# A change to a kernel

A Trainium2 kernel in raw Bass. Each change is traced through the code before it is run; then its result is given, and at the end why.

## The inputs

From the reference program:

~~~python
D_MODEL = 1024
BATCH = 1
SEQ = 256
DEPTH = 2
GRID_W = 64
CTX_LEN = 256
N_MIXERS = 2
N_ATTN_LAYERS = (DEPTH + N_MIXERS - 1) // N_MIXERS
N_LRU_LAYERS = DEPTH // N_MIXERS
HEAD_DIM = 64
N_HEADS = D_MODEL // HEAD_DIM
N_KV_HEADS = 4
GQA_GROUP = N_HEADS // N_KV_HEADS
WINDOW = 128
BLOCK = 128
ROPE_BASE = 10000.0
D_RNN = 1280
LRU_BLOCK_W = 256
N_LRU_BLOCKS = D_RNN // LRU_BLOCK_W
CONV_W = 4
CONV_LEFT = 2
LRU_C = 8.0
D_FF = 4 * D_MODEL
N_MOD = 6
EPS = 1e-6
NEG_INF = -1e30
DEPTH_2 = 1
N_Q_HEADS = 8
N_KV_HEADS_2 = 2
GQA_GROUP_2 = N_Q_HEADS // N_KV_HEADS_2
ATTN_W = N_Q_HEADS * HEAD_DIM
KV_W = N_KV_HEADS_2 * HEAD_DIM
Q_BLOCK = 128
ROPE_THETA = 10000.0
SSD_HEAD_DIM = 64
SSD_HEADS = 8
SSD_W = SSD_HEADS * SSD_HEAD_DIM
SSD_GROUPS = 2
HEADS_PER_GROUP = SSD_HEADS // SSD_GROUPS
D_STATE = 64
D_CONV = 7
CONV_CH = SSD_W + 2 * SSD_GROUPS * D_STATE
CHUNK = 128
SPLIT_SIZES = (ATTN_W, KV_W, KV_W, SSD_W, CONV_CH, 2 * SSD_HEADS, 2 * D_MODEL)
N_EXPERT_GROUPS = 4
def setup_inputs(seed=0):
    out = dict(first_inputs(seed))
    for name, value in second_inputs(seed + 1).items():
        if name != "x":
            out[name + "_2"] = value
    return out
def setup_inputs(seed=0):
    import zlib
    import numpy as np
    out = dict(_drawn_inputs(seed))
    spreads = {}
    factors = {'attn_sink': 8.0,
     'lru_conv_b': 2.769,
     'lru_b_a': 47.172,
     'lru_b_i': 23.423,
     'b_gate_2': 2.882,
     'q_norm_w_2': 8.0,
     'k_norm_w_2': 7.913,
     'conv_b_2': 3.245,
     'ssd_norm_w_2': 3.311,
     'b_router_group_2': 8.0,
     'b_router_expert_2': 20.876,
     'norm_ffn_w_2': 3.922}
    for name, (base, spread) in spreads.items():
        noise = np.random.default_rng([zlib.crc32(name.encode()), seed]).standard_normal(out[name].shape)
        drawn = base * np.exp(spread * noise) if base else spread * noise
        out[name] = __import__('jax').numpy.asarray(drawn.astype(out[name].dtype))
    for name, factor in factors.items():
        out[name] = (out[name] * factor).astype(out[name].dtype)
    return out
~~~

## The kernel

This version passes the check below. Parts that the changes do not touch are left out, as marked.

~~~python
import math
from contextlib import ExitStack
import numpy as np
import concourse.bass as bass
from concourse import mybir
from concourse.alu_op_type import AluOpType as ALU
ACT = mybir.ActivationFunctionType
F32 = mybir.dt.float32
F32R = mybir.dt.float32r
BF16 = mybir.dt.bfloat16
I32 = mybir.dt.int32
AX = mybir.AxisListType
ds = bass.ds
P = 128
D = 1024
KT = D // P
TX = 256
FF = 4096
HD = 64
# ... lines 20 to 22 left out
NSTAGE = 4
# ... lines 24 to 41 left out
        self.sem, self.psum = sem, psum
        self.uses = [0] * 8
        self.full = [0] * 8
        self.entry = {}
    def bank(self, key):
        return self.psum[self.entry[key]["b"]]
    def freed(self, key):
        e = self.entry[key]
        return f"bank{e['b']}_free", e["k"]
class Lane:
    def __init__(self, eng, name, plan):
        self.eng, self.name, self.plan, self.sem = eng, name, plan, plan.sem
# ... lines 54 to 63 left out
    def mark(self, name=None):
        name = name or self.name + "_step"
        c = self.count[name] = self.count.get(name, 0) + 1
        self.last = (name, Affine(c, self.per.get(name, 0), self.trips))
        return self.sem(name), 1
    def own(self):
        return self.at(*self.last)
    def bank_free(self, b):
        return self.at(f"bank{b}_free", Affine(self.plan.uses[b], self.uper.get(b, 0) if self.i is not None else 0))
    def take(self, key, b):
        k, per = self.plan.uses[b], self.uper.get(b, 0) if self.i is not None else 0
        self.plan.uses[b] += 1
        self.plan.entry[key] = {"b": b, "k": Affine(k + 1, per, self.trips)}
        return self.plan.psum[b]
    def fill(self, key):
        pair = self.mark(f"bank{self.plan.entry[key]['b']}_full")
        self.plan.entry[key]["full"] = self.last
        return pair
    def filled(self, key):
        return self.at(*self.plan.entry[key]["full"])
    def free(self, key):
        self.last = self.plan.freed(key)
        return self.sem(self.last[0]), 1
    def freed(self, key):
        return self.at(*self.plan.freed(key))
# ... lines 89 to 126 left out
def build(nc, x, c, ctx_in, c_ctx, ada_w, ada_b, norm_g, mlp_w1, mlp_w2, attn_w_qkv, attn_w_o, attn_sink,
          lru_w_in, lru_conv_w, lru_conv_b, lru_w_a, lru_b_a, lru_w_i, lru_b_i, lru_lam, lru_w_out,
          norm_mix_w_2, w_in_2, b_gate_2, q_norm_w_2, k_norm_w_2, w_attn_o_2, conv_w_2, conv_b_2,
# ... lines 130 to 132 left out
    with ExitStack() as stack:
        slab = {}
        def sb(name, shape, dt=F32):
            slab[name] = -(-nc.sbuf_base // 32) * 32
            return stack.enter_context(nc.sbuf_tensor(name, shape, dt))
        sems = {}
        def sem(name):
            if name not in sems:
                sems[name] = stack.enter_context(nc.semaphore(name))
            return sems[name]
        psum = [stack.enter_context(nc.psum_tensor(f"bank{b}", [P, 512], F32)) for b in range(8)]
        plan = Plan(sem, psum)
# ... lines 145 to 148 left out
        hhi = sb("act_hi", [P, KT, 512], F32R)
        hlo = sb("act_lo", [P, KT, 512], F32R)
        fhi = sb("ff_hi", [P, 4, 512], F32R)
        flo = sb("ff_lo", [P, 4, 512], F32R)
        RING_PAIRS = [(t, q) for q in (2, 3, 0, 1) for t in ("weights_hi", "weights_lo")]
        ada_in = [nc.alloc_sbuf_tensor_at(f"ada_rows_in{j}", [P, 2048], F32, offset=at)
                  for j, at in enumerate([slab["ff_hi"], slab["ff_lo"], slab["act_hi"], slab["act_hi"] + 8192,
# ... lines 156 to 162 stand in the diff
        ada_m = sb("ada_sums", [P, 512])
        params = sb("params", [P, 4, P])
        MC = sb("mod_cols", [P, 2, 6, KT, 2])
        ident = sb("ident", [P, P])
# ... lines 167 to 169 left out
        pick = sb("pick", [P, 8])
        colA = sb("col_scale", [P, KT, 2])
        colB = sb("col_shift", [P, KT, 2])
# ... lines 173 to 198 left out
        def alias(name, off, *shape):
            return nc.alloc_sbuf_tensor_at(name, [P, *shape], F32R, offset=slab["work"] + 4 * off)
# ... lines 201 to 205 left out
        def work(off, *shape):
            n = int(np.prod(shape))
            v = WORK[:, off:off + n]
            if len(shape) == 2:
                return v.rearrange("p (a b) -> p a b", a=shape[0])
            if len(shape) == 3:
                return v.rearrange("p (a b c) -> p a b c", a=shape[0], b=shape[1])
            return v
        ROWS = [
# ... lines 215 to 219 left out
            (1, 100, conv_b_2.rearrange("l (a b) -> (l a) b", b=P)),
            (2, 0, lru_conv_w.rearrange("l r (a b) -> (l r a) b", b=P)),
            (2, 40, lru_conv_b.rearrange("l (a b) -> (l a) b", b=P)),
# ... lines 223 to 233 stand in the diff
        def unit_of(kind, *args):
            if kind == "kn":
                w, k, n = args
# ... lines 237 to 253 left out
        def late(ln, u):
            return ln.i is None and TOTAL[0] and u >= first_expert_unit()
# ... lines 256 to 263 left out
        def load_unit(sp, unit):
# ... lines 265 to 267 left out
            if late(sp, u):
                before = u - len(expert_stage)
                if before < first_expert_unit():
                    before = u - NSTAGE if slot < NSTAGE else -1
                if before >= 0:
                    sp.eng.wait_ge(sem("lo_ready"), before + 1)
            elif u >= NSTAGE:
                sp.eng.wait_ge(*sp.at("lo_ready", Affine(u - NSTAGE + 1, per)))
            dims, src = unit
            dst = landing(sp, u)[:]
            if len(dims) == 2:
                dst = dst.rearrange("p (a b) -> p a b", a=dims[0])
                sp.eng.dma_start(dst, src).then_inc(sem(f"stage{slot}_full"), 16)
            else:
                assert u in GATE_UNITS
                dst = dst.rearrange("p (a b c) -> p a b c", a=dims[0], b=dims[1])
                for a in range(2):
                    sp.eng.dma_start(dst[:, a], src[:, a]).then_inc(sem(f"stage{slot}_full"), 16)
# ... lines 286 to 296 left out
        def split_hi(act, n=1):
            for _ in range(n):
                u, per = act.unit, unit_step(act)
                if act.i is None and u >= CAP.get("act", TOTAL[0] - 12 * NEXP):
                    return
                if u >= NRING:
                    act.eng.wait_ge(*act.at(USED, Affine(u - NRING + 1, per)))
                act.eng.wait_ge(*act.at(*landed(act, u)))
                act.eng.activation(whi[u % NRING][:], landing(act, u)[:], ACT.Copy).then_inc(sem("hi_ready"), 1)
                act.unit += 1
        def split_lo(dve, n=1):
            for _ in range(n):
                u, per = dve.unit, unit_step(dve)
                if dve.i is None and u >= CAP.get("dve", TOTAL[0] - 12 * NEXP):
                    return
                if u >= NRING:
                    dve.eng.wait_ge(*dve.at(USED, Affine(u - NRING + 1, per)))
                dve.eng.wait_ge(*dve.at("hi_ready", Affine(u + 1, per)))
                dve.eng.tensor_tensor(wlo[u % NRING][:], landing(dve, u)[:],
                                      whi[u % NRING][:].bitcast(F32), ALU.subtract).then_inc(sem("lo_ready"), 1)
                dve.unit += 1
# ... lines 318 to 339 left out
        def norm_at(tag, what, n):
            return sem(f"norm_{what}"), n + (NORMS.index(tag) if what == "col" else 0)
        PAIRS, SINGLES = [(0, 1), (2, 3)], [(0,), (1,)]
        PARTS = {"n0b": PAIRS, "n1": PAIRS, "n1b": SINGLES, "n2": SINGLES, "n3": SINGLES}
# ... lines 344 to 352 left out
        def part_cols(tag, part):
            tiles = PARTS[tag][part]
# ... lines 355 to 361 left out
        def turn_pe(pe, tag, part, xn_of):
            tiles = PARTS[tag][part]
            per = KT // len(TURN_BANKS[tag][part])
            for d in range(KT):
# ... lines 366 to 369 left out
                for j, tt in enumerate(tiles):
                    if d == 0:
                        pe.eng.wait_ge(*tile_at(tag, "xn", tt))
                    m = pe.eng.transpose(ps[:, j * P:(j + 1) * P], xn_of(tt)[:, d * P:(d + 1) * P], ident[:])
                m.then_inc(*pe.mark("turned_pe"))
        def turn_act(act, tag, part, shift):
            cols, who = part_cols(tag, part), part if len(PARTS[tag][part]) == 2 else 0
            per = KT // len(TURN_BANKS[tag][part])
            for d in range(KT):
# ... lines 379 to 381 left out
                if not shift:
                    act.eng.activation(hhi[:, d, cols], ps, ACT.Copy,
                                       scale=colA[:, d, 0:1]).then_inc(*act.mark("turned_hi"))
                    continue
                act.eng.activation(hhi[:, d, cols], ps, ACT.Identity, scale=colA[:, d, who:who + 1],
                                   bias=colB[:, d, who:who + 1]).then_inc(*act.mark())
                if d >= 2:
                    act.eng.wait_ge(*turned_at(tag, "lo", part, d - 2))
                act.eng.activation(tbuf[:, d % 2, cols], ps, ACT.Identity, scale=colA[:, d, who:who + 1],
                                   bias=colB[:, d, who:who + 1]).then_inc(*act.mark("turned_hi"))
        def turn_dve(dve, tag, part, shift):
            cols = part_cols(tag, part)
            per = KT // len(TURN_BANKS[tag][part])
            for d in range(KT):
                dve.eng.wait_ge(*turned_at(tag, "hi", part, d if shift else d - d % per + per - 1))
# ... lines 397 to 404 left out
        def y_stats_act(act, tt, halves, name):
            for n, (ready, src, junk) in enumerate(halves):
                act.eng.wait_ge(*ready)
                act.eng.activation(junk, src, ACT.Square, accum_out=cc[:, 2 * tt + n:2 * tt + n + 1]).then_inc(
                    *act.mark("tile_y_square" if len(halves) == 2 else None))
            act.eng.wait_ge(*act.own())
            bias = cc[:, 28:29]
            if len(halves) == 2:
                bias = cc[:, 29:30]
                act.eng.activation(bias, cc[:, 2 * tt:2 * tt + 1], ACT.Identity, scale=1.0 / D,
                                   bias=cc[:, 28:29]).then_inc(*act.mark())
                act.eng.wait_ge(*act.own())
            last = 2 * tt + len(halves) - 1
            act.eng.activation(cc[:, 8 + tt:9 + tt], cc[:, last:last + 1], ACT.Sqrt, scale=1.0 / D,
                               bias=bias).then_inc(*act.mark("tile_" + name))
        def x_stats_act(act, tt, ready, junk):
# ... lines 421 to 423 left out
            act.eng.activation(cc[:, 20 + tt:21 + tt], cc[:, 16 + tt:17 + tt], ACT.Sqrt, scale=1.0 / D,
                               bias=cc[:, 28:29]).then_inc(*act.mark("tile_x_root"))
# ... lines 426 to 432 left out
        def xn_dve(dve, tag, tt, xn):
# ... lines 434 to 436 left out
            dve.eng.tensor_scalar(xn, XC[:, tt, :], cc[:, 24 + tt:25 + tt], None, ALU.mult).then_inc(*dve.mark("tile_xn"))
        def norm_act(act, tag, tiles, xn, shift, src_ready=None):
            for n, tt in enumerate(tiles):
                if src_ready:
                    act.eng.wait_ge(*src_ready(n))
                act.eng.activation(xn[:, n, :], XC[:, tt, :], ACT.Square,
# ... lines 443 to 467 stand in the diff
            dve.eng.tensor_scalar(ss[:, 0:n], ss[:, 0:n], 1.0 / D, EPS, ALU.mult, ALU.add).then_inc(*dve.mark("norm_ms"))
            dve.eng.wait_ge(*dve.own())
            dve.eng.wait_ge(*norm_at(tag, "sd", 1))
            dve.eng.reciprocal(ss[:, 4:4 + n], rstd[:, 0:n]).then_inc(*dve.mark())
# ... lines 472 to 495 stand in the diff
            return sum(ada_buf(j) == ada_buf(p) for j in range(p + 1) if (j < 8) == (p < 8))
        def ada_full(p):
            return f"ada_in{ada_buf(p)}_full" if p < 8 else f"ada_in{ada_buf(p)}_sp_full"
        def ada_before(p):
            return max([j for j in range(p) if ada_buf(j) == ada_buf(p)], default=None)
        def ring_before(p):
            pair = RING_PAIRS[ada_buf(p) - 6][1]
            return max(u for u in range(12) if u % NRING // 2 == pair) + 1
# ... lines 504 to 513 stand in the diff
        def ada_pe(pe, bank, n=1):
            for _ in range(n):
                p = pe.ada
                if p >= 48:
                    return
                pair, k = p // 8, p % 8
                if k == 0:
                    if plan.uses[bank]:
                        pe.eng.wait_ge(*pe.bank_free(bank))
                    pe.take(("ada", pair), bank)
                pe.eng.wait_ge(sem(ada_full(p)), 16 * ada_fills(p))
                for q in range(4):
                    m = pe.eng.matmul(psum[bank][32 * q:32 * q + 32, :], adastat[:, k, :],
                                      ada_in[ada_buf(p)][:, q * 512:q * 512 + 512], start=k == 0, stop=k == 7,
                                      skip_group_check=True)
                m.then_inc(sem("ada_used"), 1)
                if k == 7:
                    plan.entry[("ada", pair)]["full"] = ("ada_used", p + 1)
                pe.ada += 1
        def ada_cols_pe(pe, pair, bank):
            pe.eng.wait_ge(*pe.bank_free(bank))
            ps = pe.take(("ada", pair, "cols"), bank)
            for j in range(4):
                m = pe.eng.matmul(ps[:, 8 * j:8 * j + 8], ada_m[:, j * P:(j + 1) * P], pick[:, :],
                                  start=True, stop=True)
            m.then_inc(*pe.fill(("ada", pair, "cols")))
        def ada_act(act, pair):
# ... lines 541 to 543 left out
            act.eng.activation(ada_m[:], plan.bank(("ada", pair))[:], ACT.Copy).then_inc(*act.free(("ada", pair)))
        def ada_dve(dve, pair):
# ... lines 546 to 549 left out
            bias = params[:, 0, layer * 48 + m0 * 8:layer * 48 + m0 * 8 + 16].rearrange("p (q j) -> p q j", q=4)
# ... lines 551 to 608 left out
        def mlp_act(act, tag, ntt, nsplit):
            T = ntt * P
            for m in range(4):
# ... lines 612 to 615 left out
                act.eng.activation(tbuf[:, m % 2, 0:T], ps[:, 0:T], ACT.Relu).then_inc(*act.free((tag, "h", m)))
                act.eng.wait_ge(*act.own())
                act.eng.activation(fhi[:, m, 0:T], tbuf[:, m % 2, 0:T], ACT.Square).then_inc(*act.mark(tag + "_m"))
                split_hi(act, nsplit)
            split_hi(act, 4)
        def mlp_dve(dve, tag, ntt, Y, nsplit):
            T = ntt * P
            for m in range(4):
# ... lines 624 to 627 left out
                dve.eng.tensor_tensor(flo[:, m, 0:T], tbuf[:, m % 2, 0:T],
                                      fhi[:, m, 0:T].bitcast(F32), ALU.subtract).then_inc(*dve.mark(tag + "_f"))
# ... lines 630 to 669 left out
        def hidden_dve(dve, group, idx, m, cols):
# ... lines 671 to 674 left out
            dve.eng.tensor_tensor(flo[:, m, cols], tbuf[:, m % 2, cols], fhi[:, m, cols].bitcast(F32),
                                  ALU.subtract).then_inc(*dve.mark("ff_lo"))
# ... lines 677 to 745 left out
        FOUR, TWO = [0, 1, 2, 3], [0, 1]
# ... lines 747 to 751 left out
        xn0 = work(0, 4, D)
        xn = work(6144, 4, D)
# ... lines 754 to 770 left out
        R, I, SUM, GT = work(0, 4, 512), work(2048, 4, 512), work(5120, 10, TX), work(7680, 10, TX)
# ... lines 772 to 791 left out
        def rt(n, *shape):
            v = WORK[:, 7680 + 32 * n:7680 + 32 * n + int(np.prod(shape))]
            if len(shape) == 2:
                return v.rearrange("p (a b) -> p a b", a=shape[0])
            if len(shape) == 3:
                return v.rearrange("p (a b c) -> p a b c", a=shape[0], b=shape[1])
# ... lines 798 to 811 left out
        def slots(b):
            return (hhi, hlo, slice(TX + P * b, TX + P * b + P)) if b < 2 else (G3H, G3L, slice(0, P))
# ... lines 814 to 818 left out
        def small_loads(e):
            for a, n, src in ((0, 64, q_norm_w_2[0:1, :]), (64, 64, k_norm_w_2[0:1, :]),
# ... lines 821 to 823 left out
                e.dma_start(small[:, a:a + n], src.to_broadcast([P, n])).then_inc(sem("smalls"), 16)
            e.dma_start(wdt[:], w_in_2[0].rearrange("(k p) n -> p k n", p=P)[:, :, 2048:2064]).then_inc(
                sem("w_small"), 16)
            e.dma_start(wrt[:, :, 0:4], w_router_group_2[0].rearrange("(k p) n -> p k n", p=P)).then_inc(
                sem("w_small"), 16)
# ... lines 829 to 834 stand in the diff
                    if n == 0 and kq == 3:
                        sp.eng.dma_start(rope[:].rearrange("p a b c -> p (a b c)"), rope_tables).then_inc(sem("tables"), 16)
                        sp.eng.dma_start(sink[:], attn_sink[0:1, :].to_broadcast([P, 16])).then_inc(sem("sinks"), 16)
            small_loads(sp.eng)
            for n in range(2):
                for kq in range(4):
                    if n == 1 and kq == 0:
                        ada_load(sp.eng, 8, 48)
                    load_unit(sp, unit_of("kn", attn_w_o[0], 2 * kq, slice(n * 512, n * 512 + 512)))
            def mlp_units(layer, group):
                for what in MLP_ORDER:
                    if what[0] == "h":
                        load_unit(sp, unit_of("m", mlp_w1[layer], ds(group * 512 + int(what[1]) * P, P)))
                    elif what[0] == "y":
# ... lines 849 to 914 left out
            12 * NEXP,
        ))
# ... lines 917 to 935 stand in the diff
                    for tt in range(4):
                        b = (n % 2) * 4 + tt
# ... lines 938 to 943 left out
                        for kk in range(2):
                            k = 2 * kq + kk
                            if n == 0 and tt == 0:
                                t.wait_ge(*norm_at("n0", "h", k + 1))
                            m = three(pe, psum[b][:], wh[:, kk, :], wl[:, kk, :], hhi[:, k, tok], hlo[:, k, tok],
                                      k == 0, k == KT - 1, False)
# ... lines 950 to 955 stand in the diff
                        t.wait_ge(*pe.bank_free((n % 2) * 4 + tt))
                    ps = pe.take(("turn", n, tt), (n % 2) * 4 + tt)
                    t.wait_ge(*pe.freed(("qkv", n, tt)))
                    for j in range(4 if n < 2 else 2):
                        m = t.transpose(ps[:, j * P:(j + 1) * P], tm[:, tt, j * P:(j + 1) * P], ident[:])
                    m.then_inc(*pe.fill(("turn", n, tt)))
# ... lines 962 to 967 left out
            def scores(h):
                j, c, a, qt = HALVES[h]
                if h == 0:
                    t.wait_ge(sem("const"), 3)
                    for n in range(3):
                        for tt in range(4):
                            t.wait_ge(*pe.freed(("turn", n, tt)))
# ... lines 975 to 1590 left out
                scatter(2, 0)
                scatter(2, 1)
        @block.scalar
# ... lines 1594 to 1612 stand in the diff
                    ps = plan.bank(("qkv", n, tt))
                    if n:
                        s.wait_ge(*act.filled(("turn", n - 1, tt)))
                    if n < 2:
                        o = tm[:, tt, :].rearrange("p (j h e) -> p h j e", j=4, h=2)
                        i = s.activation(o, ps[:].rearrange("p (h j e) -> p h j e", h=2, j=4), ACT.Copy)
                    else:
                        s.activation(tm[:, tt, 0:256], ps[:, 0:256], ACT.Copy).then_inc(*act.mark())
                        i = s.activation(V[:, tt, :, :], ps[:, 256:512].rearrange("p (g e) -> p g e", g=4), ACT.Copy)
                    i.then_inc(*act.free(("qkv", n, tt)))
                    split_hi(act, 2)
            def turned_x(n):
                for tt in (0, 1):
                    s.wait_ge(*act.filled(("turn", n, tt)))
                    ps = plan.bank(("turn", n, tt))
                    dst = qT[:, 4 * n:4 * n + 4, tt * P:(tt + 1) * P] if n < 2 else kT[:, :, tt * P:(tt + 1) * P]
                    w = 4 if n < 2 else 2
                    s.activation(dst, ps[:, 0:w * P].rearrange("p (a b) -> p a b", a=w), ACT.Copy).then_inc(*act.free(("turn", n, tt)))
# ... lines 1631 to 1635 left out
            for h in range(33):
                if h < 32:
# ... lines 1638 to 1642 left out
                    for i in range(2):
                        s.wait_ge(*act.filled(("S", h, i)))
                        ps = plan.bank(("S", h, i))
                        s.activation(prob[h % 3][:, i, 0:nk], ps[:, 0:nk], ACT.Exp, bias=sm[:, 0, at + i:at + i + 1],
                                     scale=HD ** -0.5,
# ... lines 1648 to 1650 left out
                if h:
                    a = HALVES[h - 1][2]
                    for n in range(len(key_tiles(HALVES[h - 1][3])) // 2):
# ... lines 1654 to 1657 left out
                        s.activation(pT[:, 2 * n:2 * n + 2, a, :], ps[:].rearrange("p (k t) -> p k t", k=2),
                                     ACT.Copy).then_inc(*act.free(("PT", h - 1, n)))
                if h in ADA_TURN:
                    ada_act(act, ADA_TURN[h])
                if h == 28:
                    s.wait_ge(sem("ada_used"), 32)
                    CAP["act"] = 14
                    split_hi(act, 2)
                if h == 31:
                    s.wait_ge(sem("lam_abs"), 1)
                    s.activation(scr[:, 1, 0:20], scr[:, 0, 0:20], ACT.Exp, scale=-1.0).then_inc(*act.mark("lam_exp"))
            spread_act(act, "g0a", rows_a, 2)
            s.wait_ge(sem("ada_used"), 48)
# ... lines 1671 to 1686 left out
            s.wait_ge(*norm_at("n0b", "col", 1))
# ... lines 1688 to 1720 left out
            s.wait_ge(*norm_at("n1", "col", 1))
# ... lines 1722 to 1734 left out
            def lru_a(n):
                for m in (0, 1):
# ... lines 1737 to 1741 left out
                    s.activation(U[n % 2][:, m, :], ps[:], ACT.Identity, scale=params[:, 2, 20 + c:21 + c],
                                 bias=params[:, 2, 40 + c:41 + c]).then_inc(*act.mark("tap0"))
# ... lines 1744 to 1746 left out
            def lru_b(n):
                if n:
                    s.wait_ge(sem("lru_sum"), 2 * n)
                for kind, dst, col in (("a", R, 50), ("i", I, 70)):
                    for md in range(4):
# ... lines 1752 to 1754 left out
                        s.activation(dst[:, md, :], ps[:], ACT.Sigmoid,
                                     bias=params[:, 2, col + c:col + c + 1]).then_inc(*act.free((kind, n, md)))
                s.wait_ge(*act.own())
                s.wait_ge(sem("coef"), 1)
                for md in range(4):
                    c = (md % 2) * 10 + 2 * n + md // 2
                    s.activation(A[:, md, :], R[:, md, :], ACT.Exp, scale=coef[:, c:c + 1]).then_inc(*act.mark())
# ... lines 1762 to 1839 left out
            def xbc_tap(m):
                s.wait_ge(*act.filled(("xbc", m)))
                ps = plan.bank(("xbc", m))
                s.activation(xbt(m), ps[:, 0:TX], ACT.Identity, scale=params[:, 3, 18 + m:19 + m],
                             bias=params[:, 1, 100 + m:101 + m]).then_inc(*act.mark("tap0_2"))
# ... lines 1845 to 1860 left out
            for b in range(5):
# ... lines 1862 to 1869 left out
                for hh in range(4):
                    s.wait_ge(*act.filled(("S2", b, hh // 2)))
                    ps = plan.bank(("S2", b, hh // 2))
                    i = s.activation(prob2[:, hh, :], ps[:, (hh % 2) * 256:(hh % 2) * 256 + 256], ACT.Exp,
                                     bias=sm[:, 0, hh:hh + 1], scale=HD ** -0.5, accum_out=sm[:, 1, hh:hh + 1])
# ... lines 1875 to 1879 left out
                if b == 0:
                    s.wait_ge(sem("dt_abs"), 1)
                    s.activation(scr[:, 1, 0:32], scr[:, 0, 0:32], ACT.Exp, scale=-1.0).then_inc(*act.mark())
# ... lines 1883 to 1893 left out
            for tt in TWO:
                s.wait_ge(*act.filled(("xs", tt)))
                ps = plan.bank(("xs", tt))
                s.activation(xs[:, tt, :], ps[:], ACT.Copy).then_inc(*act.free(("xs", tt)))
# ... lines 1898 to 1912 left out
            for d in range(4):
# ... lines 1914 to 1917 left out
                s.activation(tbuf[:, d % 2, 0:TX], ps[:, 0:TX], ACT.Copy,
                             scale=params[:, 1, 96 + d:97 + d]).then_inc(*act.free(("turns", d)))
            split_hi(act, 4)
            for d in range(KT):
# ... lines 1922 to 1926 left out
                s.activation(tbuf[:, d % 2, 0:TX], ps[:, 0:TX], ACT.Copy).then_inc(*act.free(("turnm", d)))
# ... lines 1928 to 1930 left out
            s.wait_ge(*norm_at("n3", "col", 1))
            for part in range(2):
                turn_act(act, "n3", part, False)
            for tt in TWO:
                s.activation(XNH[:, tt, :], xn0[:, tt, :], ACT.Copy).then_inc(*act.mark("xn_hi"))
# ... lines 1936 to 1938 left out
            for d in range(KT):
                s.wait_ge(*act.filled(("gather", d)))
                ps = plan.bank(("gather", d))
                s.activation(hhi[:, d, TX:512], ps[:, 0:TX], ACT.Copy, scale=colA[:, d, 0:1]).then_inc(*act.mark())
                s.activation(G3H[:, d, :], ps[:, TX:384], ACT.Copy, scale=colA[:, d, 0:1]).then_inc(*act.mark("g_hi"))
                if d % 2:
                    split_hi(act, 1)
            for tt in TWO:
                s.wait_ge(*act.filled(("select", tt)))
                ps = plan.bank(("select", tt))
                s.activation(SELT[:, :, tt * P:tt * P + P], ps[:, 0:384].rearrange("p (b t) -> p b t", b=3),
                             ACT.Copy).then_inc(*act.free(("select", tt)))
            split_hi(act, 4)
            def expert_silu(p):
# ... lines 1953 to 1964 left out
                s.activation(tbuf[:, p % 2, :], ps[:], ACT.Silu).then_inc(*act.free(("h", p, 0)))
            def expert_hidden_hi(p):
                c0 = TX * (p % 2)
                if dense(p):
                    for half in range(2):
                        s.wait_ge(*act.freed(("h", p, 1, half)))
                        s.activation(fhi[:, 2 * half:2 * half + 2, c0:c0 + TX],
                                     silu_buf[:, half, :].rearrange("p (m t) -> p m t", m=2),
                                     ACT.Copy).then_inc(*act.mark("e_hi"))
# ... lines 1974 to 1976 left out
                s.activation(fhi[:, :, c0:c0 + P], ps[:].rearrange("p (f t) -> p f t", f=4),
                             ACT.Copy).then_inc(*act.mark("e_hi"))
            def block_hi(b):
                for n in range(2):
# ... lines 1981 to 1984 left out
                    s.activation(Yhl[:, 2 * (b % 2), n * 512:n * 512 + 512], ps[:], ACT.Copy).then_inc(*act.mark("y_hi"))
# ... lines 1986 to 1996 left out
        def _(v):
            dve = Lane(v, "dve", plan)
            def cols(layer, first, gain_row, name):
                for w in range(2):
                    v.scalar_tensor_tensor(out=colA[:, :, w], in0=MC[:, layer, first + 1, :, w], scalar=1.0,
                                           in1=gain(layer, gain_row), op0=ALU.add, op1=ALU.mult).then_inc(*dve.mark())
                v.tensor_copy(colB[:], MC[:, layer, first, :, :]).then_inc(*dve.mark(name))
# ... lines 2004 to 2026 left out
            v.memset(adastat[:], 0.0).then_inc(*dve.mark())
            v.wait_ge(*dve.own())
# ... lines 2029 to 2040 stand in the diff
                h4 = heads // 2 if heads == 8 else heads
                if heads == 8:
                    o = dst.rearrange("p (j h e) -> p h j e", j=4, h=2)
                    i0 = src.rearrange("p (h j e) -> p h j e", h=2, j=4)
                    cb = cosb.unsqueeze(1).unsqueeze(1).to_broadcast([P, 2, 4, HD])
                    t2 = tmp.rearrange("p (h j e) -> p h j e", h=2, j=4)
                else:
                    o = dst.rearrange("p (j e) -> p j e", j=heads)
                    i0 = src.rearrange("p (j e) -> p j e", j=heads)
# ... lines 2050 to 2052 left out
                sw = src.rearrange("p (h s a e) -> p h s a e", h=heads, s=2, a=2)
# ... lines 2054 to 2060 left out
            def keep_x(n):
                for tt in (0, 1):
                    v.wait_ge(*dve.filled(("qkv", n, tt)))
                    ps = plan.bank(("qkv", n, tt))
                    if n:
                        v.wait_ge(*dve.filled(("turn", n - 1, tt)))
                    heads = 8 if n < 2 else 4
                    i = swap_rope(ps, tt, n, heads, tm[:, tt, 0:heads * 64], tbuf[:, tt, 0:heads * 64])
# ... lines 2069 to 2073 left out
            def turned_ctx(n):
                for tt in (2, 3):
                    v.wait_ge(*dve.filled(("turn", n, tt)))
# ... lines 2077 to 2079 left out
                    v.tensor_copy(dst, ps[:, 0:w * P].rearrange("p (a b) -> p a b", a=w)).then_inc(*dve.free(("turn", n, tt)))
# ... lines 2081 to 2094 left out
            for h in range(34):
# ... lines 2096 to 2124 left out
                if h >= 3 and h % 2:
# ... lines 2126 to 2131 left out
                    v.tensor_copy(hhi[:, chunks, tok], ov).then_inc(*dve.mark())
                    v.wait_ge(*dve.own())
                    v.tensor_tensor(hlo[:, chunks, tok], ov, hhi[:, chunks, tok].bitcast(F32),
                                    ALU.subtract).then_inc(*dve.free(("O", b)))
# ... lines 2136 to 2184 left out
            for hi, w, lo in ((wdt_hi, wdt, wdt_lo), (wrt_hi, wrt, wrt_lo)):
                v.tensor_copy(hi[:], w[:]).then_inc(*dve.mark())
                v.wait_ge(*dve.own())
                v.tensor_tensor(lo[:], w[:], hi[:].bitcast(F32), ALU.subtract).then_inc(*dve.mark())
# ... lines 2189 to 2227 left out
            def conv_taps(ps, dst, col, taps, centre, seqs, key):
                src = ps[:, 0:seqs * TX].rearrange("p (s t) -> p s t", s=seqs)
# ... lines 2230 to 2537 left out
            for n in range(2):
                for tt in TWO:
                    v.wait_ge(*dve.filled(("so", n, tt)))
                    ps = plan.bank(("so", n, tt))
                    src = gt2[:, tt, D + n * 512:D + n * 512 + 512]
# ... lines 2543 to 2642 left out
            v.tensor_tensor(logit[:, :, 4], f2, f1, ALU.subtract).then_inc(*dve.mark("r_logit"))
# ... lines 2644 to 2664 left out
            for d in range(KT):
                v.wait_ge(sem("g_hi"), d + 1)
                ps = plan.bank(("gather", d))
                v.scalar_tensor_tensor(out=hlo[:, d, TX:512], in0=ps[:, 0:TX], scalar=colA[:, d, 0:1],
                                       in1=hhi[:, d, TX:512].bitcast(F32), op0=ALU.mult,
                                       op1=ALU.subtract).then_inc(*dve.mark())
                v.scalar_tensor_tensor(out=G3L[:, d, :], in0=ps[:, TX:384], scalar=colA[:, d, 0:1],
                                       in1=G3H[:, d, :].bitcast(F32), op0=ALU.mult,
                                       op1=ALU.subtract).then_inc(*dve.free(("gather", d)))
# ... lines 2674 to 2695 left out
            def expert_hidden_lo(p):
                c0 = TX * (p % 2)
                if dense(p):
                    for half in range(2):
                        v.wait_ge(sem("e_hi"), hidden_count(p - 1) + half + 1)
                        ms = slice(2 * half, 2 * half + 2)
                        v.tensor_tensor(flo[:, ms, c0:c0 + TX], silu_buf[:, half, :].rearrange("p (m t) -> p m t", m=2),
                                        fhi[:, ms, c0:c0 + TX].bitcast(F32), ALU.subtract).then_inc(*dve.mark("e_f"))
# ... lines 2704 to 2706 left out
                v.tensor_tensor(flo[:, :, c0:c0 + P], ps[:].rearrange("p (f t) -> p f t", f=4),
                                fhi[:, :, c0:c0 + P].bitcast(F32), ALU.subtract).then_inc(*dve.free(("T", p)))
# ... lines 2709 to 2717 left out
            def block_lo(b):
                for n in range(2):
# ... lines 2720 to 2722 left out
                    v.tensor_tensor(Yhl[:, 2 * (b % 2) + 1, at], ps[:], Yhl[:, 2 * (b % 2), at].bitcast(F32),
                                    ALU.subtract).then_inc(*dve.free(("y", b, n)))
# ... lines 2725 to 2758 left out
        def _(g):
            pool = Lane(g, "pool", plan)
            g.memset(prow, 0.0).then_inc(*pool.mark("prow_zero"))
            g.memset(ident[:], 0.0).then_inc(*pool.mark())
            g.wait_ge(*pool.own())
# ... lines 2764 to 2770 stand in the diff
            g.wait_ge(*pool.own())
            pv = pick[:].rearrange("p (q w) -> p q w", q=4)
            g.affine_select(out=pv, in_=pv, compare_op=ALU.not_equal, fill=1.0, base=0,
                            pattern=[[-32, 4], [-1, 2]], channel_multiplier=1).then_inc(*pool.mark("pick"))
# ... lines 2775 to 2777 left out
            g.affine_select(out=band[:, 0, :], in_=band[:, 0, :], compare_op=ALU.is_ge, fill=NEG, base=0,
                            pattern=[[-1, P]], channel_multiplier=1).then_inc(*pool.mark())
            g.wait_ge(*pool.own())
# ... lines 2781 to 2787 stand in the diff
                            pattern=[[-1, 4]], channel_multiplier=1).then_inc(*pool.mark())
            g.wait_ge(*pool.own())
            g.affine_select(out=bias_pick[:], in_=bias_pick[:], compare_op=ALU.not_equal, fill=1.0, base=-32,
# ... lines 2791 to 2812 left out
            e.dma_start(XC[:, 0:2, :], x_v).then_inc(sem("x_in"), 16)
# ... lines 2814 to 2853 left out
    for i, (shape, dtype) in enumerate(_OUTS):
# ... lines 2855 to 2860 left out
~~~

## The check

Each version is built for the chip and then run in the instruction-level simulator with its race detector on. The run must end, and the outputs must be finite and agree with the reference within bounds. A version can fail by a data race, a semaphore race, a deadlock, NaN or inf, wrong values, a read of memory that it has not written, or a refusal by the build. The simulator fills memory that was never written with NaN and refuses most reads of bytes that still belong to an earlier tile. The race detector takes semaphore waits and drains, with what follows from them, as order. Queue order serves between TensorE's matmuls and transposes, except in the row-tile case below; on another engine it does not order a compute instruction's write after an earlier compute instruction's read, whatever the distance. It also counts as data races, when nothing orders them, two engines on one PSUM bank and 32-partition quadrant, reads included; two matmuls from different row tiles of one tiling mode into one bank and quadrant; and two Pool instructions in which different Q7 cores both read or both write the same 16 partitions, the cores being counted from each operand's start partition. A wait on an engine's compute instruction covers its earlier compute instructions. Most reads of SBUF or PSUM bytes last written under another tensor's name are refused, padding included.

## Change 1, to the kernel above

~~~diff
--- before.py
+++ after.py
@@ -156,7 +156,7 @@
                                           slab["act_lo"], slab["act_lo"] + 8192]
                                          + [slab[f"{t}{2 * q}"] for t, q in RING_PAIRS])]
         assert all(slab[f"{t}{2 * q + 1}"] == slab[f"{t}{2 * q}"] + 4096 for t, q in RING_PAIRS)
-        ADA_BUF = [0, 1, 2, 3, 4, 5, 0, 1] + 3 * [0, 1, 6, 7, 8, 9, 10, 11, 12, 13] + [0, 1, 8, 9, 10, 11, 12, 13, 0, 1]
+        ADA_BUF = [0, 1, 2, 3, 4, 5, 6, 7] + 3 * [0, 1, 6, 7, 8, 9, 10, 11, 12, 13] + [0, 1, 8, 9, 10, 11, 12, 13, 0, 1]
         WORK = sb("work", [P, 11264])
         tbuf = sb("turn", [P, 2, 512])
         adastat = sb("ada_stat", [P, KT, 32])
@@ -223,11 +223,13 @@
             (2, 50, lru_b_a.rearrange("l r (a b) -> (l r a) b", b=P)),
             (2, 70, lru_b_i.rearrange("l r (a b) -> (l r a) b", b=P)),
             (2, 90, lru_lam.rearrange("l r (a b) -> (l r a) b", b=P)),
-            (3, 0, conv_w_2.rearrange("l r (a b) -> (l r a) b", b=P)),
+        ]
+        ROWS_C = [
             (3, 42, c.rearrange("l (a b) -> (l a) b", b=P)),
             (3, 50, c_ctx.rearrange("(a b) -> a b", b=P)),
+            (3, 0, conv_w_2.rearrange("l r (a b) -> (l r a) b", b=P)),
         ]
-        prow = work(0, 4, P)
+        prow = work(10240, 4, P)
         GM = params[:, 1, :]
         def gain(layer, r):
             return GM[:, layer * 32 + r * 8:layer * 32 + r * 8 + 8]
@@ -443,25 +445,6 @@
                                    accum_out=ss[:, n:n + 1]).then_inc(*act.mark("norm_ss"))
             act.eng.wait_ge(*norm_at(tag, "ms", 1))
             act.eng.activation(rstd[:, 0:len(tiles)], ss[:, 0:len(tiles)], ACT.Sqrt).then_inc(*act.mark("norm_sd"))
-        def norm_act2(act, tag, tiles, shift, two):
-            width = 128 * len(tiles)
-            for d in range(KT):
-                act.eng.wait_ge(*act.filled((tag, "turn", d)))
-                ps = plan.bank((tag, "turn", d))
-                if d >= 2:
-                    act.eng.wait_ge(*norm_at(tag, "h", d - 1))
-                if two:
-                    for w in range(2):
-                        i = act.eng.activation(tbuf[:, d % 2, w * 256:w * 256 + 256], ps[:, w * 256:w * 256 + 256],
-                                               ACT.Identity, scale=colA[:, d, w:w + 1], bias=colB[:, d, w:w + 1])
-                        if w == 0:
-                            i.then_inc(*act.mark())
-                elif shift:
-                    i = act.eng.activation(tbuf[:, d % 2, 0:width], ps[:, 0:width], ACT.Identity,
-                                           scale=colA[:, d, 0:1], bias=colB[:, d, 0:1])
-                else:
-                    i = act.eng.activation(tbuf[:, d % 2, 0:width], ps[:, 0:width], ACT.Copy, scale=colA[:, d, 0:1])
-                i.then_inc(*act.free((tag, "turn", d)))
         def norm_dve(dve, tag, tiles, xn):
             n = len(tiles)
             dve.eng.wait_ge(*norm_at(tag, "ss", n))
@@ -472,24 +455,6 @@
             dve.eng.wait_ge(*dve.own())
             for j, tt in enumerate(tiles):
                 dve.eng.tensor_scalar(xn[:, j, :], XC[:, tt, :], ss[:, 4 + j:5 + j], None, ALU.mult).then_inc(*dve.mark("norm_xn"))
-        def norm_dve2(dve, tag, tiles):
-            width = 128 * len(tiles)
-            for d in range(KT):
-                dve.eng.wait_ge(*dve.freed((tag, "turn", d)))
-                dve.eng.tensor_copy(hhi[:, d, 0:width], tbuf[:, d % 2, 0:width]).then_inc(*dve.mark())
-                dve.eng.wait_ge(*dve.own())
-                dve.eng.tensor_tensor(hlo[:, d, 0:width], tbuf[:, d % 2, 0:width],
-                                      hhi[:, d, 0:width].bitcast(F32), ALU.subtract).then_inc(*dve.mark("norm_h"))
-        def norm_pe(pe, tag, tiles, xn):
-            for d in range(KT):
-                if plan.uses[6 + d % 2]:
-                    pe.eng.wait_ge(*pe.bank_free(6 + d % 2))
-                ps = pe.take((tag, "turn", d), 6 + d % 2)
-                for j in range(len(tiles)):
-                    if d == 0:
-                        pe.eng.wait_ge(*norm_at(tag, "xn", j + 1))
-                    m = pe.eng.transpose(ps[:, j * P:(j + 1) * P], xn[:, j, d * P:(d + 1) * P], ident[:])
-                m.then_inc(*pe.fill((tag, "turn", d)))
         def ada_buf(p):
             return ADA_BUF[p]
         def ada_fills(p):
@@ -504,10 +469,11 @@
         def ada_load(g, first, end):
             for p in range(first, end):
                 pair, k = p // 8, p % 8
-                if ada_before(p) is not None:
-                    g.wait_ge(sem("ada_used"), ada_before(p) + 1)
-                elif ada_buf(p) >= 6:
+                before = ada_before(p)
+                if p >= 8 and ada_buf(p) >= 6 and (before is None or before < 8):
                     g.wait_ge(sem(USED), ring_before(p))
+                elif before is not None:
+                    g.wait_ge(sem("ada_used"), before + 1)
                 g.dma_start(ada_in[ada_buf(p)][:], ada_w[pair // 3, k * P:(k + 1) * P,
                                                          (pair % 3) * 2048:(pair % 3) * 2048 + 2048]).then_inc(
                     sem(ada_full(p)), 16)
@@ -829,6 +795,7 @@
             e.dma_start(wrt[:, :, 4:20], w_router_expert_2[0].rearrange("(k p) n -> p k n", p=P)).then_inc(
                 sem("w_small"), 16)
         def stream_sp(sp):
+            ada_load(sp.eng, 5, 8)
             for n in range(3):
                 for kq in range(4):
                     load_unit(sp, unit_of("kn", attn_w_qkv[0], 2 * kq, slice(n * 512, n * 512 + 512)))
@@ -917,19 +884,31 @@
         @block.tensor
         def _(t):
             pe = Lane(t, "pe", plan)
+            def first_turns(d0, d1):
+                for d in range(d0, d1):
+                    if plan.uses[4 + d % 4]:
+                        t.wait_ge(*pe.bank_free(4 + d % 4))
+                    ps = pe.take(("n0", "turn", d), 4 + d % 4)
+                    for j in range(4):
+                        if d == 0:
+                            t.wait_ge(*norm_at("n0", "xn", j + 1))
+                        m = t.transpose(ps[:, j * P:(j + 1) * P], xn0[:, j, d * P:(d + 1) * P], ident[:])
+                    m.then_inc(*pe.fill(("n0", "turn", d)))
+            t.wait_ge(sem("rows_c"), 16 * len(ROWS_C))
+            t.wait_ge(sem("const"), 1)
+            ps = pe.take("params_c", 0)
+            t.transpose(ps[:, 0:P], prow[:, 3, :], ident[:]).then_inc(*pe.fill("params_c"))
+            t.wait_ge(sem("stat"), 1)
+            t.wait_ge(sem("pick"), 1)
+            ada_pe(pe, 1, 5)
+            first_turns(0, 4)
             t.wait_ge(sem("rows"), 16 * len(ROWS))
-            t.wait_ge(sem("const"), 1)
-            if plan.uses[0]:
-                t.wait_ge(*pe.bank_free(0))
-            ps = pe.take("params", 0)
-            for n in range(4):
+            ps = pe.take("params", 2)
+            for n in range(3):
                 m = t.transpose(ps[:, n * P:(n + 1) * P], prow[:, n, :], ident[:])
             m.then_inc(*pe.fill("params"))
-            t.wait_ge(sem("stat"), 1)
-            t.wait_ge(sem("pick"), 1)
-            ada_pe(pe, 1, 8)
+            ada_pe(pe, 1, 3)
             ada_cols_pe(pe, 0, 1)
-            norm_pe(pe, "n0", FOUR, xn0)
             def qkv(n):
                 for kq in range(4):
                     wh, wl = unit_begin(pe, (2, 512))
@@ -950,6 +929,8 @@
                         if kq == 3 and tt < 3:
                             m.then_inc(*pe.fill(key))
                     unit_end(pe, m, ("qkv", n, 3) if kq == 3 else None)
+                    if n == 0 and kq < 2:
+                        first_turns(4 + 2 * kq, 6 + 2 * kq)
             def turn_qk(n):
                 for tt in range(4):
                     if plan.uses[(n % 2) * 4 + tt]:
@@ -1594,19 +1575,34 @@
         def _(s):
             act = Lane(s, "act", plan)
             s.wait_ge(sem("prow_zero"), 1)
+            for tile, r, src in ROWS_C:
+                s.dma_start(prow[r:r + src.shape[0], tile, :], src).then_inc(sem("rows_c"), 16)
             for tile, r, src in ROWS:
                 s.dma_start(prow[r:r + src.shape[0], tile, :], src).then_inc(sem("rows"), 16)
-            s.wait_ge(*act.filled("params"))
-            ps = plan.bank("params")
-            s.activation(params[:].rearrange("p a b -> p (a b)"), ps[:], ACT.Copy).then_inc(*act.free("params"))
+            s.wait_ge(*act.filled("params_c"))
+            s.activation(params[:, 3, :], plan.bank("params_c")[:, 0:P], ACT.Copy).then_inc(*act.free("params_c"))
             s.wait_ge(*act.own())
             s.activation(zc[:], params[:, 3, 42:58], ACT.Silu).then_inc(*act.mark("silu_c"))
             norm_act(act, "n0", FOUR, xn0, True, lambda n: (sem(("x_in", "ctx_in")[n // 2]), 16))
-            split_hi(act, 4)
+            s.wait_ge(*act.filled("params"))
+            s.activation(params[:, 0:3, :].rearrange("p a b -> p (a b)"), plan.bank("params")[:, 0:3 * P],
+                         ACT.Copy).then_inc(*act.free("params"))
             ada_act(act, 0)
+            split_hi(act, 1)
             s.wait_ge(*norm_at("n0", "col", 1))
-            norm_act2(act, "n0", FOUR, True, True)
-            split_hi(act, 2)
+            for d in range(KT):
+                s.wait_ge(*act.filled(("n0", "turn", d)))
+                ps = plan.bank(("n0", "turn", d))
+                if d >= 2:
+                    s.wait_ge(*norm_at("n0", "h", d - 1))
+                for w in range(2):
+                    i = s.activation(tbuf[:, d % 2, w * 256:w * 256 + 256], ps[:, w * 256:w * 256 + 256], ACT.Identity,
+                                     scale=colA[:, d, w:w + 1], bias=colB[:, d, w:w + 1])
+                    if w == 0:
+                        i.then_inc(*act.mark())
+                i.then_inc(*act.free(("n0", "turn", d)))
+                if d % 2:
+                    split_hi(act, 1 if d < 7 else 2)
             def keep_ctx(n):
                 for tt in (2, 3):
                     s.wait_ge(*act.filled(("qkv", n, tt)))
@@ -2029,12 +2025,19 @@
             v.wait_ge(sem("silu_c"), 1)
             v.tensor_copy(adastat[:, :, 0:2], zc[:].rearrange("p (w k) -> p k w", w=2)).then_inc(*dve.mark("stat"))
             norm_dve(dve, "n0", FOUR, xn0)
-            split_lo(dve, 4)
+            v.wait_ge(*dve.freed("params"))
             ada_dve(dve, 0)
             v.wait_ge(*dve.own())
             cols(0, 0, 0, "norm_col")
-            norm_dve2(dve, "n0", FOUR)
-            split_lo(dve, 2)
+            split_lo(dve, 1)
+            for d in range(KT):
+                v.wait_ge(*dve.freed(("n0", "turn", d)))
+                v.tensor_copy(hhi[:, d, :], tbuf[:, d % 2, :]).then_inc(*dve.mark())
+                v.wait_ge(*dve.own())
+                v.tensor_tensor(hlo[:, d, :], tbuf[:, d % 2, :], hhi[:, d, :].bitcast(F32),
+                                ALU.subtract).then_inc(*dve.mark("norm_h"))
+                if d % 2:
+                    split_lo(dve, 1 if d < 7 else 2)
             def swap_rope(ps, tt, n, heads, dst, tmp):
                 cosb, sinb = rope[:, tt, 0, :], rope[:, tt, 1, :]
                 src = ps[:, 0:heads * 64]
@@ -2764,7 +2767,7 @@
             g.affine_select(out=ident[:], in_=ident[:], compare_op=ALU.not_equal, fill=1.0, base=0,
                             pattern=[[-1, P]], channel_multiplier=1).then_inc(*pool.mark("const"))
             g.wait_ge(*pool.own())
-            ada_load(g, 0, 6)
+            ada_load(g, 0, 5)
             g.tensor_copy(identb[:], ident[:]).then_inc(*pool.mark("const"))
             g.wait_ge(*pool.own())
             g.memset(pick[:], 0.0).then_inc(*pool.mark())
@@ -2781,7 +2784,6 @@
             g.affine_select(out=band[:, 1, :], in_=band[:, 1, :], compare_op=ALU.is_ge, fill=NEG, base=0,
                             pattern=[[1, P]], channel_multiplier=-1).then_inc(*pool.mark("const"))
             g.wait_ge(*pool.own())
-            ada_load(g, 6, 8)
             g.memset(bias_pick[:], 0.0).then_inc(*pool.mark())
             g.wait_ge(*pool.own())
             g.affine_select(out=bias_pick[:], in_=bias_pick[:], compare_op=ALU.not_equal, fill=1.0, base=0,
~~~

### Trace

1. Hunks in order.
- `ADA_BUF`: p=6,7 move from buffers 0,1 to 6,7 (ring memory).
- `ROWS` splits off `ROWS_C` (three tile-3 rows); `prow` moves from `work(0,..)` to `work(10240, 4, P)`.
- `norm_act2`, `norm_dve2`, `norm_pe` are removed.
- `ada_load`: order of its wait conditions.
- SP now loads p=5..7 before its first unit.
- PE: `first_turns` on banks 4-7; `params_c` in bank 0, `params` in bank 2; `ada_pe` as 5+3 in bank 1; turns 4-7 inside `qkv(0)`.
- ACT: new semaphore `rows_c`, two params copies, an inlined turn loop with splits 1+1+1+1+2.
- DVE: a wait on `freed("params")`, the matching loop and splits.
- Pool: loads p=0..4 only, and its load of p=6,7 is gone.

2. `ADA_BUF` has 8+30+10 = 48 entries. `RING_PAIRS[0]` is `weights_hi` q=2 and `[1]` is `weights_lo` q=2. Buffers 6 and 7 are therefore slots 4,5 of hi and lo, two 4096-byte tensors each, matching [P, 2048] F32 = 8192 bytes. Can a split overwrite them before the ada matmuls read them? Unit 4 is the first in slot 4. ACT splits unit 0, then 1, 2, 3 at d=1, 3, 5, then 4, 5 at d=7. All but unit 0 follow `norm_at("n0","col",1)`, which DVE raises after `ada_dve(dve, 0)`, whose input is `ada_cols_pe`, issued on PE after all eight p. TensorE matmuls complete in program order, as the Trainium skill's TensorE page states. DVE's own writes of `wlo[4]` come after the same `ada_dve`. Closed by the `norm_col` wait. The later reads use the names `whi`/`wlo`, written by the splits.

3. `ada_load` by hand.
- p=5,6,7: `before` None and p<8, so no wait. Those bytes are untouched so far.
- p=8: buffer 0, before=0, `ada_used` >= 1. That is p=0, the last reader.
- p=9: before=1, wait 2.
- p=10: buffer 6, before=6 <8, so `USED` >= `ring_before(10)`: the u below 12 with u%8 in {4,5} are 4,5, giving 6. This is the same wait as before the change. Units 4 and 5 are used after p=6 in PE order.
- p=12: before None, ring wait.
- p=20: before=10, `ada_used` 11.
- p=47: buffer 1; buffer 1 last at p=39, wait 40.

Fills: p=5..7 each give 1 on `ada_in5_full`, `ada_in6_full`, `ada_in7_full`. From p=8 on the count starts again on `_sp_full`. Each semaphore has one issuer, so no mixed increments.

4. `prow` spans floats 10240..10752 of 11264, in bounds. `xn0` is 0..4096 and `xn` is 6144..10240, both disjoint. Pool zeroes `prow`; ACT waits `prow_zero`, then issues both row groups; PE waits `rows_c` at 16·3 = 48 and `rows` at its full total. The full total proves that all data landed. Tile 3 gets rows 42..50, 50..58 and 0..42. The printed `ROWS` entries use tiles 1 and 2; the first few are left out. Transposing tile 3 while tiles 0-2 land touches different columns. Could a later user of 10240..10752 overrun the read? The region's later users are partly left out. The projection results come after PE's `params` transposes in PE order, so ordinary consumers are covered.

5. Does moving `prow` open `xn0` to an early write? `norm_act` now writes `xn0` before `params` is transposed, but the two no longer overlap. DVE overwrites the squares only after `norm_ss` 4. PE's turns wait `norm_xn` 1..4 at d=0.

6. Params readers. ACT's `params_c` copy frees bank 0; `act.own()` waits `bank0_free` 1 before Silu reads columns 42..58. Tiles 0-2 are copied after `filled("params")`. DVE reads biases in tile 0 and gains in tile 1 after `freed("params")`. ACT's later reads of its own copy follow the `norm_col` wait, which follows DVE's wait on it. The ordering holds.

7. Startup cycle? PE: `params_c` needs rows_c and const 1. `stat` needs DVE, which needs `silu_c`, which needs the `params_c` copy, already filled. `ada_pe(1,5)` needs p=0..4, which Pool issues without a wait. `pick` follows on Pool. `first_turns(0,4)` needs `norm_xn`, from DVE's `norm_dve`, which needs ACT's `norm_act`, which ACT reaches before waiting on `params`. DVE gives `norm_ms` before its new wait. PE then fills `params`, runs p=5..7 (SP loads without waits), and `ada_cols_pe` waits `bank1_free` 1 from `ada_act`. ACT arrives there after its params copy. No cycle.

8. Banks. Ada accumulates in bank 1 with start at k=0 only; the interruptions write banks 4-7 and 2, so no first-matmul clear reaches bank 1. Turns 0..3 take banks 4..7 and turns 4..7 take them again, after `bank4_free`..`bank7_free` reach 1. `qkv(0)` holds banks 0..3 open while turns 4..7 run elsewhere. Its bank waits stand in left-out lines, but the earlier program already gave them banks both used and fresh, so a count-based wait fits. Every take has one free: `params_c`, `params` and each turn by ACT.

9. Steady loop.
- kq=0 needs h 1,2 and unit 0. Turns 0..3 are filled, and unit 0 was split before the loop on both engines.
- Then turns 4,5 wait for frees of turns 0,1. ACT d=0,1 need no `norm_h`.
- kq=1 needs h 3,4 and unit 1, split after d=1: ACT raises `hi_ready` 2 before waiting for h in d=2.
- Then turns 6,7 need turns 2,3 freed.
- kq=2 needs h 5,6 (turns 4,5 already issued) and unit 2, split after d=3.
- kq=3 needs h 7,8 and unit 3, split after d=5.

At d=7, units 4 and 5 are split; their SP loads wait `lo_ready` 1 and 2, long met. Totals are 6 on both engines, equal to the old 4+2.

10. Buffers in the loop. ACT rewrites `tbuf[:, d % 2]` for d>=2 after `norm_h` >= d-1, which is DVE's finish of d-2. DVE reads after the bank free, attached to w=1, which covers w=0. `hhi` overlies ada buffers 2,3 and `hlo` 4,5; DVE writes them after `ada_dve`, hence after all p<8. `xn0` is still read by turn 7 after kq=1; qkv results are evacuated only after fills at kq=3, later in PE order.

11. Removed helpers: the wait `norm_at(tag,"ms",1)` takes no tag offset, which fits a single user, n0; the other tags have `PARTS` and `turn_pe`. Operands are ordinary: fp32 PSUM reads by ACT, SBUF by DVE, no Pool access to PSUM. Three semaphores are new (`rows_c`, `ada_in6_full`, `ada_in7_full`); the total is not printed, but the Trainium skill gives 256 per core and a growth of three is small.

12. No fault was found. The riskiest new access is the load of p=6,7 into ring slots 4,5 with no wait, closed by the `norm_at("n0","col",1)` wait before units 4,5 are split. Next are the turns inside `qkv(0)`, closed by frees that ACT reaches without needing later PE work. The remaining doubt lies in left-out users of the tail of `WORK`. A pass is forecast.

Verdict before the run: it passes the check (chance of passing: 87 in 100).

### Result

The version passed the check. It also gave the right result on a Trainium2 chip.

## Why change 1 passed

A near version failed with a data race:

~~~text
RaceCondition: Single-core race (core 0)
WRITE(work) without proper synchronization with prior op WRITE(work) that updates rows to 16, but this WRITE only waited on rows >= 0. The prior op is SDMA packets on HWDGE queue of Activation (qActDynamicHW) engines 0,1,2,3,4,5,6,7,8,9,10,11,12,13,14,15 (#3 on engine 0).
Prior Instruction I-8013 : ACT DMACopy out=[dt.float32@work_set:[[11264, 96], [1, 128]]] in=[dt.float32@in_ada_b_dram_set:[[128, 96], [1, 128]]] queue=qActDynamicHW mode=Copy oob_is_err=True cce_op=AluOpType.bypass single_packet=False ant_dge_precooked=True  update:S[rows]+=16
[cut]
~~~

From that version to this one:

~~~diff
--- before.py
+++ after.py
@@ -230,5 +230,5 @@
             (3, 0, conv_w_2.rearrange("l r (a b) -> (l r a) b", b=P)),
         ]
-        prow = work(0, 4, P)
+        prow = work(10240, 4, P)
         GM = params[:, 1, :]
         def gain(layer, r):
~~~

The easiest break is the early start of the n0 norm. ACT used to wait on `filled("params")`, which PE gives only after `t.wait_ge(sem("rows"), 16 * len(ROWS))`. It now waits on `filled("params_c")`, which stands behind `rows_c` and `const` but not behind `rows`. `norm_act` then writes its squares into `xn0 = work(0, 4, D)`, floats 0 to 4096, while the `ROWS` DMAs may still be landing in `prow`.

`prow = work(10240, 4, P)` keeps this right: floats 10240 to 10752 meet neither `xn0` nor `xn` (6144 to 10240).

With `prow = work(0, 4, P)` the two share floats 0 to 512. The near version's message shows it: I-8013, an ACT-queue DMA from `in_ada_b` into `work`, brings `rows` to 16, and a later write of `work` "only waited on rows >= 0". The printed part of the message does not name the later instruction; likely it is the first Square of `norm_act`. The rule comes from the message: a write over a DMA's destination needs proper synchronization with that DMA, here a wait on `rows` or on something that follows such a wait. The Trainium skill's DMA page agrees that only the full increment shows the data landed. Issuing both from ACT does not order them.

The kernel before the change also had `prow` at 0. There the `filled("params")` wait before `norm_act` protected it.

The trace in hindsight. The forecast was right. Step 5 decided it: the squares now come before the `params` transpose, and `xn0` no longer overlaps `prow`. Step 4 supplies the range 10240..10752. Step 12 ranked the p=6,7 loads as riskiest and named the tail of `WORK` only as a doubt; the near run shows the position of `prow` carries real weight.

Steps 2 and 3 rest on `NRING`, and step 8 on the bank waits of `qkv`, all in left-out lines. The simulator pass settles for that run the open doubts about later users of the tail of `WORK`, those bank waits and the semaphore total. The separate chip run gave the right result.

To carry over. When a wait on all input rows is split so that compute starts after only some have landed, check that no early write of that compute overlaps the buffer the remaining DMAs still fill, even when one engine issues both.
